# Two-block network with mixers, routed experts, attention, pooling and state-space layers

A Trainium2 kernel in Tile, and a series of changes to it. Each change is traced through the code, then its result is given.

The kernel keeps the activations of 256 positions in SBUF as eight chunks of 128 features, in `self.x`, and runs a first block of two mixer and expert layers and then a second block with attention, feed-forward, pooling and state-space layers. TensorE multiplies weights and activations that are split into a high and a low part, three matmuls per product in `mm3`, and accumulates in PSUM banks drawn from tagged rings. Weights stream by DMA into the `raw` ring and are split into the `wh` and `wl` rings by ScalarE with VectorE or GpSimd. Python generators such as `ada`, `head` and `state` interleave independent work in code order, where `fill` advances `ada` and `turn` advances `state` one step at a time. Tile derives all semaphores from the accesses to each tile, and a tile takes over a ring slot only when the earlier holder's last access is done.

## The inputs

The reference program's inputs, by name, type and shape:

~~~text
x: float32 [1, 256, 1024]
c: float32 [1, 1024]
ctx: float32 [1, 256, 1024]
c_ctx: float32 [1024]
w_ada: float32 [2, 1024, 6144]
b_ada: float32 [2, 6144]
g_mix: float32 [2, 1024]
g_ffn: float32 [2, 1024]
w_in: float32 [2, 1024, 2576]
conv_w: float32 [2, 31, 512]
conv_b: float32 [2, 512]
conv_ln_g: float32 [2, 512]
conv_ln_b: float32 [2, 512]
ssd_conv_w: float32 [2, 5, 1024]
ssd_conv_b: float32 [2, 1024]
dt_bias: float32 [2, 2, 8]
a_log: float32 [2, 2, 8]
d_skip: float32 [2, 8]
ssd_norm_g: float32 [2, 512]
w_out: float32 [2, 1024, 1024]
w_router_group: float32 [2, 1024, 4]
b_router_group: float32 [2, 4]
w_router_expert: float32 [2, 1024, 16]
b_router_expert: float32 [2, 16]
w_gate: float32 [2, 16, 1024, 256]
w_up: float32 [2, 16, 1024, 256]
w_down: float32 [2, 16, 256, 1024]
g_final: float32 [1024]
mix_norm_g_2: float32 [4, 1024]
ffn_norm_g_2: float32 [4, 1024]
final_norm_g_2: float32 [1024]
fox_w_in_2: float32 [2, 1024, 3088]
fox_b_f_2: float32 [2, 16]
fox_w_out_2: float32 [2, 1024, 1024]
s5_w_in_2: float32 [1, 1024, 1024]
s5_a_re_2: float32 [1, 64, 64]
s5_a_im_2: float32 [1, 64, 64]
s5_log_dt_2: float32 [1, 64]
s5_b_re_2: float32 [1, 64, 64, 16]
s5_b_im_2: float32 [1, 64, 64, 16]
s5_c_re_2: float32 [1, 64, 16, 64]
s5_c_im_2: float32 [1, 64, 16, 64]
s5_d_2: float32 [1, 1024]
s5_w_glu_2: float32 [1, 1024, 2048]
pool_w_2: float32 [1, 4, 256, 256]
pool_b_2: float32 [1, 1024]
pool_scale_2: float32 [1, 1024]
ffn_w_gate_up_2: float32 [4, 1024, 5632]
ffn_w_down_2: float32 [4, 2816, 1024]
~~~

## The kernel

This version passes the check below. Parts that the changes do not touch are left out, as marked.

~~~python
from contextlib import ExitStack
import concourse.bass as bass
import concourse.tile as tile
from concourse import mybir
from concourse._compat import with_exitstack
F32 = mybir.dt.float32
F32R = mybir.dt.float32r
I32 = mybir.dt.int32
BF16 = mybir.dt.bfloat16
AF = mybir.ActivationFunctionType
ALU = mybir.AluOpType
AX = mybir.AxisListType
PSUM = bass.MemoryType.PSUM
P = 128
D = 1024
KC = D // P
T = 256
EPS = 1e-6
LN_EPS = 1e-5
N_EXP = 16
class Net:
    def __init__(self, ctx, tc, inp, out):
        self.ctx, self.tc, self.nc, self.i, self.out = ctx, tc, tc.nc, inp, out
        self.cp = ctx.enter_context(tc.tile_pool(name="consts", bufs=1))
        self.x = self.cp.tile([P, KC, T], F32, name="x")
        self.dp = ctx.enter_context(tc.tile_pool(name="scratch", bufs=1, space=bass.MemoryType.DRAM))
    def mm(self, out, a, b, start, stop):
        self.nc.tensor.matmul(out, a, b, start=start, stop=stop, skip_group_check=True)
    def mm3(self, out, wh, wl, xh, xl, start, stop):
        self.mm(out, wh, xh, start, False)
        self.mm(out, wh, xl, False, False)
        self.mm(out, wl, xh, False, stop)
    def split(self, hi, lo, src, lo_eng=None):
        self.nc.scalar.activation(hi, src, AF.Copy)
        (lo_eng or self.nc.vector).tensor_tensor(lo, src, hi.bitcast(F32), op=ALU.subtract)
    def wpool(self, c, raw, w):
        self.wp = c.enter_context(self.tc.tile_pool(name="weights", bufs=1))
        self.wbufs = raw, w
    def raw(self, src, a, n):
        r = self.wp.tile([P, a, n], F32, name="raw", tag="raw", bufs=self.wbufs[0])
        self.nc.sync.dma_start(r, src)
        return r
    def piece(self, src, shape, lo_eng=None, pool=None, n=2):
        p, n = (pool, n) if pool else (self.wp, self.wbufs[1])
        wh = p.tile([P] + shape, F32R, name="wh", tag="wh", bufs=n)
        wl = p.tile([P] + shape, F32R, name="wl", tag="wl", bufs=n)
        self.split(wh, wl, src, lo_eng)
        return wh, wl
    def consts(self):
        nc, cp = self.nc, self.cp
        jp = cp.tile([P, P], I32, name="jp")
        nc.gpsimd.iota(jp, pattern=[[1, P]], base=0, channel_multiplier=-1)
        def mask(dst, op):
            nc.vector.tensor_scalar(dst, jp, 0.0, None, op0=op)
        self.ident = cp.tile([P, P], F32, name="ident")
        mask(self.ident, ALU.is_equal)
        self.ones = cp.tile([P, P], F32, name="ones")
        nc.vector.memset(self.ones, 1.0)
        cp = self.c1p
        self.MA = cp.tile([P, 4, P], F32, name="MA")
# ... lines 61 to 63 left out
        self.GT = cp.tile([P, P], F32, name="GT")
        mask(self.GT, ALU.is_lt)
        self.LT = cp.tile([P, P], F32, name="LT")
        mask(self.LT, ALU.is_gt)
        self.LTb = cp.tile([P, P], BF16, name="LTb")
        nc.vector.tensor_copy(self.LTb, self.LT)
        self.onesb = cp.tile([P, P], BF16, name="onesb")
        nc.vector.memset(self.onesb, 1.0)
        self.identb = self.cp.tile([P, P], BF16, name="identb")
        nc.vector.tensor_copy(self.identb, self.ident)
        self.cm4 = cp.tile([P, 4, P], BF16, name="cm4")
        for q in range(4):
            nc.vector.tensor_scalar(self.cm4[:, q], self.LT if q > 1 else self.GT, -1e30, None, op0=ALU.mult)
        self.cmask = self.cp.tile([P, 2, P], BF16, name="cmask")
# ... lines 78 to 80 left out
        self.eps = self.cp.tile([P, 2], F32, name="eps")
        nc.vector.memset(self.eps[:, 0:1], EPS)
        nc.vector.memset(self.eps[:, 1:2], LN_EPS)
        self.pick = self.cp.tile([P, 16], F32R, name="pick")
# ... lines 85 to 87 left out
        self.rsn = [cp.tile([P, 2 * T], F32, name="rs1"), self.cp.tile([P, T], F32, name="rs2")]
    def columns(self, name, parts, q):
        nc = self.nc
        n = sum(r for _, r in parts)
        t = self.tmp.tile([n, P], F32, name="colraw", tag="colraw", bufs=2)
# ... lines 93 to 96 left out
        ps = self.pm.tile([P, n], F32, name="colps", tag="mm")
        nc.tensor.transpose(ps, t, self.ident[:n, :n])
        o = self.c1p.tile([P, n], F32, name=name)
        nc.vector.tensor_copy(o, ps)
        return o
    def rstd(self, r, ps, n, eps=0):
        self.nc.scalar.activation(r, ps, AF.Sqrt, bias=self.eps[:, eps:eps + 1], scale=1.0 / n)
        self.nc.vector.reciprocal(r, r)
    def block1(self):
        nc, tc, i = self.nc, self.tc, self.i
        with ExitStack() as c1:
            self.wpool(c1, 5, 3)
            self.c1p = c1.enter_context(tc.tile_pool(name="consts1", bufs=1))
            self.consts()
            self.big = c1.enter_context(tc.tile_pool(name="big", bufs=1))
            self.hs = [self.x, self.big.tile([P, KC, T], F32, name="hc")]
            self.AD = [self.c1p.tile([P, 48, 2], F32, name=f"AD{l}") for l in range(2)]
            self.A = [self.c1p.tile([P, 2, KC, 2], F32, name=f"A{l}") for l in range(2)]
            self.PV = [None, None]
            self.adag = [self.ada(0), self.ada(1)]
            for l in range(2):
                with ExitStack() as c2:
                    self.tmp = c2.enter_context(tc.tile_pool(name="tmp", bufs=1))
                    self.pm = c2.enter_context(tc.tile_pool(name="pm", bufs=8, space=PSUM))
                    self.mmtag, self.t2b = "mm", 5
                    if l == 0:
                        self.load_x()
                    self.mixer(l)
                self.moe(l, 96 if l else 128)
    def load_x(self):
        nc, i = self.nc, self.i
        c16 = self.tmp.tile([16, P], F32, name="c16")
        nc.scalar.dma_start(c16[0:8], i["c"].rearrange("a (k p) -> (a k) p", p=P))
        nc.scalar.dma_start(c16[8:16], i["c_ctx"].rearrange("(k p) -> k p", p=P))
        ps = self.pm.tile([P, 16], F32, name="c16p", tag="mm")
        nc.tensor.transpose(ps, c16, self.ident[:16, :16])
        sc = self.tmp.tile([P, 16], F32, name="silc")
        nc.scalar.activation(sc, ps, AF.Silu)
        self.sc4 = self.c1p.tile([P, KC, 4], F32R, name="sc4")
        src = sc.rearrange("p (s k) -> p k s", s=2)
        nc.vector.tensor_copy(self.sc4[:, :, 0:2], src)
        nc.vector.tensor_tensor(self.sc4[:, :, 2:4], src, self.sc4[:, :, 0:2].bitcast(F32), op=ALU.subtract)
        self.fill(1)
        xr = []
        for s, name in enumerate(("x", "ctx")):
            xr.append(self.raw(i[name].rearrange("a (j p) d -> p (a j) d", p=P), 2, D))
        self.params(0, nc.scalar)
        self.fill(1)
        self.ssq_begin(2)
        for k in range(KC):
            ps = self.pm.tile([P, 4, P], F32, name="xps", tag="mm")
# ... lines 148 to 150 left out
            for s in range(2):
                (nc.scalar.copy if s else nc.vector.tensor_copy)(self.hs[s][:, k], ps[:, 2 * s:2 * s + 2].rearrange("p j t -> p (j t)"))
            self.ssq_add(k)
            if k % 4 == 3:
                self.fill(1)
        self.ssq_end()
        self.fill(4)
    def params(self, l, q):
        i = self.i
# ... lines 160 to 170 left out
        dsk = cp.tile([P, 4], F32, name=f"dsk{l}")
# ... lines 172 to 174 left out
        dtb = cp.tile([P, 16], F32, name=f"dtb{l}")
        q.dma_start(dtb, i["dt_bias"][l].rearrange("(a d) h -> a (d h)", a=1).broadcast_to([P, 16]))
        al = cp.tile([P, 16], F32, name=f"al{l}")
# ... lines 178 to 180 left out
    def ada(self, l):
        nc, i = self.nc, self.i
        w = i["w_ada"][l].rearrange("(k p) n -> p k n", p=P)
        AD, A = self.AD[l], self.A[l]
        for b in range(3):
            rows = self.c1p.tile([P, 4, P], F32, name="adar", tag="adar", bufs=1)
            nc.gpsimd.memset(rows, 0.0)
            for a in range(4):
                g = 4 * b + a
                ps = self.pm.tile([4, 512], F32, name="adaps", tag=self.mmtag)
                for half in range(2):
                    r = self.raw(w[:, 4 * half:4 * half + 4, 512 * g:512 * g + 512], 4, 512)
                    for q in range(2):
                        wh, wl = self.piece(r[:, 2 * q:2 * q + 2], [2, 512], None if l == 0 and b == 0 else nc.gpsimd)
                        for kk in range(2):
                            k = 4 * half + 2 * q + kk
                            self.mm(ps, self.sc4[:, k], wh[:, kk], k == 0, False)
                            self.mm(ps, self.sc4[:, k], wl[:, kk], False, k == 7)
                    if half == 0:
                        yield
                nc.scalar.activation(rows[32 * a:32 * a + 4], ps.rearrange("p (j n) -> p j n", j=4), AF.Copy)
                if a < 3:
                    yield
            pv = self.PV[l]
            pt = self.pm.tile([P, 4, P], F32, name="adat", tag=self.mmtag)
            for j in range(4):
                nc.tensor.transpose(pt[:, j], rows[:, j], self.ident)
            pt = pt.rearrange("p j (a r) -> p a j r", r=32)
            sl = slice(16 * b, 16 * b + 16)
            o = AD[:, sl].rearrange("p (a j) s -> p a j s", j=4)
            for a in range(4):
                nc.vector.tensor_tensor(o[:, a], pt[:, a, :, 0:2], pv["b_ada"][:, 16 * b + 4 * a:16 * b + 4 * a + 4, None].to_broadcast([P, 4, 2]), op=ALU.add)
            nc.vector.tensor_tensor(o, o, pt[:, :, :, 2:4], op=ALU.add)
            if b != 1:
                n, at, gn = (0, 8, "g_mix") if b == 0 else (1, 32, "g_ffn")
                nc.vector.scalar_tensor_tensor(A[:, n], AD[:, at:at + 8], 1.0, pv[gn][:, :, None].to_broadcast([P, 8, 2]),
                                               op0=ALU.add, op1=ALU.mult)
            yield
    def fill(self, n):
        for _ in range(n):
            for g in self.adag:
                if next(g, self) is not self:
                    break
    def vec(self, l, v, k, s):
        return self.AD[l][:, 8 * v + k, s:s + 1]
    def ssq_begin(self, streams):
        self.ssq, self.ssn = self.pm.tile([P, streams * T], F32, name="ssq", tag="mm"), streams
    def ssq_add(self, k):
        n = self.ssn * T
        sq = self.tmp.tile([P, n], F32, name="sq", tag="t2", bufs=self.t2b)
        for s in range(self.ssn):
            self.nc.scalar.activation(sq[:, s * T:s * T + T], self.hs[s][:, k], AF.Square)
        self.mm(self.ssq, self.ones, sq, k == 0, k == KC - 1)
    def ssq_end(self):
        r = self.rs1 = self.rsn[0][:, :2 * T] if self.ssn == 2 else self.rsn[1]
        self.nc.scalar.activation(r, self.ssq, AF.Sqrt, bias=self.eps[:, 0:1], scale=1.0 / D)
        self.nc.vector.reciprocal(r, r)
    def modulated(self, l, which, streams, out_f=None, each=None):
# ... lines 239 to 243 left out
        for k in range(KC):
            t = self.tmp.tile([P, n], F32, name="nrm", tag="t2", bufs=self.t2b)
            f = self.tmp.tile([P, n], F32, name="nrmf", tag="t2", bufs=self.t2b) if out_f is None else out_f[:, k, :n]
# ... lines 247 to 255 left out
    def b16(self, name, dt=F32R, shape=None):
        return self.big.tile(shape or [P, KC, 2 * T], dt, name=name, tag="b16", bufs=5)
    def mixer(self, l):
        nc, i = self.nc, self.i
        last = l == 1
        NS = 1 if last else 2
        NX = T * NS
        win = i["w_in"][l].rearrange("(k p) n -> p k n", p=P)
        wdr = self.raw(win[:, :, 2560:2576], KC, 16)
        wd = self.wp.tile([P, KC, 32], F32R, name="wd32", tag="wh", bufs=self.wbufs[1])
# ... lines 266 to 268 left out
        p0 = [self.pm.tile([P, NX], F32, name="proj", tag="mm") for _ in range(2)]
        pt = self.pm.tile([32, 4 * P], F32, name="tmw", tag="mm")
        def first(k, xh, xl):
            self.mm(pt, wd[:, k], xh[:, k], k == 0, False)
            self.mm(pt, wd[:, k], xl[:, k], False, k == KC - 1)
            for q in range(2):
                self.mm3(p0[q], w0[q][0][:, k], w0[q][1][:, k], xh[:, k, :NX], xl[:, k, :NX], k == 0, k == KC - 1)
# ... lines 276 to 278 left out
        dt = self.tmp.tile([P, 4, 16], F32, name="dt")
        dta = self.tmp.tile([P, 4, 16], F32, name="dta")
        bc = lambda t: t[:, None, :].to_broadcast([P, 4, 16])
        a = self.tmp.tile([P, 16], F32, name="aneg")
# ... lines 283 to 288 left out
        def proj(wh, wl, n):
            ps = self.pm.tile([P, n], F32, name="proj", tag="mm")
            for k in range(KC):
                self.mm3(ps, wh[:, k], wl[:, k], xh[:, k, :n], xl[:, k, :n], k == 0, k == KC - 1)
            return ps
        cz = self.b16("cz", F32)
        convs = []
        def conv(n):
            while n and convs:
                if next(convs[0], self) is self:
                    convs.pop(0)
                else:
                    n -= 1
        def step(n):
            conv(n)
            if not last:
                self.fill(1)
# ... lines 306 to 333 left out
        ssq = self.pm.tile([P, NX], F32, name="ssq", tag="mm")
# ... lines 335 to 337 left out
        r = self.tmp.tile([P, NX], F32, name="rstd", tag="rstd", bufs=1)
# ... lines 339 to 343 left out
        def wout(m, k0, k1):
            if k0 == 0:
                if m % 2 == 0:
                    ws["raw"] = self.raw(wo[:, :, P * m:P * m + 256], KC, 256)
                ws[m] = self.piece(ws["raw"][:, :, m % 2 * P:m % 2 * P + P], [KC, P])
                ps[m] = self.pm.tile([P, NX], F32, name="wout", tag="mm")
            for k in range(k0, k1):
                self.mm3(ps[m], ws[m][0][:, k], ws[m][1][:, k], mh[:, k, :NX], ml[:, k, :NX], k == 0, k == KC - 1)
# ... lines 352 to 367 left out
    def turned(self, ps, n, TC, pm, tmp, tag):
        nc = self.nc
        o = tmp.tile([2 * n, TC * P], F32, name="tmo", tag="t2", bufs=self.t2b)
        nc.scalar.copy(o, ps)
        pt = pm.tile([P, TC, 2 * n], F32, name="tmt", tag=tag)
        for j in range(TC):
            nc.tensor.transpose(pt[:, j], o[:, j * P:j * P + P], self.ident[:2 * n, :2 * n])
        return pt
    def softplus(self, out, x, shape, pool=None):
        nc = self.nc
        t = lambda n: (pool or self.tmp).tile([x.shape[0]] + shape, F32, name=n, tag=n, bufs=1)
# ... lines 379 to 390 left out
    def gated(self, c, pu, pg, NS):
        nc = self.nc
        sg = self.tmp.tile([P, NS * T], F32, name="sg", tag="t2", bufs=self.t2b)
        nc.scalar.activation(sg, pg, AF.Sigmoid)
        vp = self.tmp.tile([P, 376 if c < 2 else T], F32, name="vp", tag="vp" if c < 2 else "vq", bufs=2)
# ... lines 396 to 404 left out
        if NS == 2:
            vc = self.tmp.tile([P, T + 30], F32, name="vc", tag="vc", bufs=4)
# ... lines 407 to 438 left out
    def conv5(self, l, c, ps, xbc, ns):
        nc, pv = self.nc, self.PV[l]
        xr = self.tmp.tile([P, ns, T + 4], F32, name="xr", tag="t2", bufs=self.t2b)
# ... lines 442 to 444 left out
        y = self.tmp.tile([P, ns, T], F32, name="c5", tag="t2", bufs=self.t2b)
# ... lines 446 to 450 left out
    def conv_norm(self, l, cz, NX):
        nc, pv = self.nc, self.PV[l]
        t = lambda n: self.tmp.tile([P, NX], F32, name=n, tag="t2", bufs=self.t2b)
        pm = self.pm.tile([P, NX], F32, name="mu", tag="mm")
# ... lines 455 to 461 left out
        ps = self.pm.tile([P, NX], F32, name="ssq", tag="mm")
# ... lines 463 to 469 left out
        r = self.tmp.tile([P, NX], F32, name="rstd", tag="rstd", bufs=1)
# ... lines 471 to 477 left out
    def decays(self, dta, NS):
        nc, tmp, pm = self.nc, self.tmp, self.pm
        def parts(t, src):
            nc.gpsimd.memset(t.bitcast(F32), 0.0)
            nc.scalar.activation(t[0:16], src, AF.Copy)
            nc.vector.tensor_tensor(t[32:48], src, t[0:16].bitcast(F32), op=ALU.subtract)
        rows = []
        for s in range(NS):
            pr = pm.tile([16, 2, 2, P], F32, name="pr", tag="mm")
            for j in range(2):
                self.mm(pr[:, j], dta[:, 2 * s + j], self.MA[:, 0:4:3], j == 0, j == 1)
            rows.append(tmp.tile([P, 2, 2, P], F32R, name="rt", tag="rt", bufs=2))
            parts(rows[s], pr)
        pf = pm.tile([16, 2, T], F32, name="pf", tag="mm")
# ... lines 492 to 495 left out
        ef = tmp.tile([16, 2, T], F32, name="ef", tag="t2", bufs=self.t2b)
        nc.scalar.activation(ef, pf, AF.Exp)
        erow = tmp.tile([P, 2, T], F32R, name="erow")
        parts(erow, ef)
        pc = pm.tile([P, 2, 2, 4, 8], F32, name="pc", tag="mm")
# ... lines 501 to 503 left out
        cols = tmp.tile([P, 2, 2, 4, 8], F32, name="dcol")
# ... lines 505 to 507 left out
    def scaled(self, j, xbc, xdt, dt):
        nc = self.nc
        hd = lambda t: t.rearrange("p (h d) -> p h d", d=64)
        pt = self.pm.tile([P, 512], F32, name="ptx", tag="mm")
        for c in range(4):
            nc.tensor.transpose(pt[:, c * P:c * P + P], xbc[:, c, j * P:j * P + P], self.ident)
        for d in range(2):
            nc.vector.tensor_tensor(hd(xdt[:, 2 * j + d]), hd(pt), dt[:, j, 8 * d:8 * d + 8, None].to_broadcast([P, 8, 64]), op=ALU.mult)
    def ssd(self, l, xbc, xdt, cz, dt, dta, rows, NS, ssq, conv, cnorm):
# ... lines 517 to 525 left out
        def states():
            pw = pm.tile([P, 2, 16], F32, name="pw", tag="mm")
# ... lines 528 to 533 left out
            wst = tmp.tile([P, 2, 16], F32, name="wst")
# ... lines 535 to 537 left out
            for j in (2, 3):
                pt = pm.tile([P, 512], F32, name="ptx", tag="mm")
# ... lines 540 to 544 left out
                pb = pm.tile([P, 2, P], F32, name="ptb", tag="mm")
                for g in range(2):
                    nc.tensor.transpose(pb[:, g], xbc[:, 4 + g, js], self.ident)
                nc.scalar.activation(bt[:, j - 2], pb, AF.Copy)
                yield
            for d in range(2):
                ph = pm.tile([P, 512], F32, name="ph", tag="mm")
                for g in range(2):
                    gs = slice(g * T, g * T + T)
                    for j in range(2):
                        self.mm(ph[:, gs], bt[:, j, g], xw[:, j, d, gs], j == 0 and g == 0, j == 1)
                nc.scalar.activation(h0[:, d], ph, AF.Copy)
                yield
        def finish(s, c):
            sl = slice(s * T, s * T + T)
            y = xbc[:, c, sl]
            nc.gpsimd.tensor_tensor(y, y, cz[:, 4 + c, sl], op=ALU.mult)
            sq = tmp.tile([P, T], F32, name="sq", tag="t2", bufs=self.t2b)
            nc.scalar.activation(sq, y, AF.Square)
            return lambda: self.mm(ssq[:, sl], self.ones, sq, c == 0 and s == NS - 1, c == 3)
        def carry(c):
            y, cT = xbc[:, c, 0:T], xbc[:, 6 + c // 2, 0:T]
            pz = pm.tile([P, 2, T], F32, name="pz", tag="mm")
            eA = tmp.tile([P, 2, T], F32, name="eA", tag="t2", bufs=self.t2b)
            for e in range(2):
                pA = pm.tile([P, 2, T], F32, name="pA", tag="mm")
                for d in range(2):
                    h = 8 * d + 2 * c + e
                    self.mm(pA[:, d], self.pick[:, h:h + 1].to_broadcast([P, P]), erow[:, d], d == 0, d == 1)
                hs = slice(64 * e, 64 * e + 64)
                nc.scalar.activation(eA[hs], pA[hs], AF.Copy)
            for d in range(2):
                self.mm(pz[:, d], h0[:, d, c * P:c * P + P], cT, d == 0, d == 1)
            nc.vector.tensor_tensor(eA, eA, pz, op=ALU.mult)
            nc.gpsimd.tensor_tensor(y, y, eA[:, 0], op=ALU.add)
            nc.gpsimd.tensor_tensor(y, y, eA[:, 1], op=ALU.add)
        pgs, pys, later = {}, {}, []
        def head(n, s, c, e):
            h = 2 * c + e
            E = es[:, n % 4]
            L = pm.tile([P, 4, P], F32, name="L", tag="mm")
            if c % 2 == 0 and e == 0:
                pg = pgs[s, c // 2] = pm.tile([P, 4, P], F32, name="pg", tag="mm")
                for j in range(2):
                    self.mm(pg[:, 2 * j:2 * j + 2], xbc[:, 4 + c // 2, s * T + j * P:s * T + j * P + P], xbc[:, 6 + c // 2, s * T:s * T + T], j == 0, j == 1)
            for d in range(2):
                self.mm(L[:, 2 * d:2 * d + 2], self.pick[:, 8 * d + h:8 * d + h + 1].to_broadcast([P, P]), RT[s][:, :, d], d == 0, False)
            exp = lambda o, b, q, d, j: nc.scalar.activation(E[:, o], L[:, b], AF.Exp, bias=cols[:, q, d, 2 * s + j, h:h + 1])
            exp(1, 1, 1, 0, 0)
            exp(2, 2, 1, 1, 1)
            yield
            self.mm(L, self.identb, self.cm4, False, True)
            for o, b, d, j in ((0, 0, 0, 0), (3, 3, 1, 1), (4, 2, 1, 0), (5, 1, 0, 1)):
                exp(o, b, 0, d, j)
# ... lines 599 to 602 left out
            if e == 0:
                pys[s, c] = pm.tile([P, T], F32, name="py", tag="mm")
# ... lines 605 to 611 left out
            if e:
                y = xbc[:, c, s * T:s * T + T]
                nc.vector.scalar_tensor_tensor(y, y, pv["dsk"][:, c:c + 1], py, op0=ALU.mult, op1=ALU.add)
                later.append((s, c))
        live, n, before = [], 0, states()
        todo = [(s, c, e) for s in reversed(range(NS)) for c in range(4) for e in range(2)]
        half = len(todo) // 2
        sums = []
        while todo or live or later:
            if todo:
                live.insert(0, head(n, *todo.pop(0)))
            live = [g for g in live if next(g, self) is not self]
            while sums:
                sums.pop(0)()
            if next(before, self) is self and later:
                s, c = later.pop(0)
                if s == 0:
                    carry(c)
                sums.append(finish(s, c))
            if n < half:
                conv(8)
            elif n == half:
                conv(1000)
            else:
                next(cnorm, None)
            if l == 0 and n % 2 and n < 16:
                self.fill(1)
            n += 1
        for f in sums:
# ... lines 641 to 643 left out
    def moe(self, l, cap):
        nc, tc, i = self.nc, self.tc, self.i
        NS = 2 if l == 0 else 1
        NT, TC = NS * T, 2 * NS
        FAR = 1 << 20
        with ExitStack() as c2:
            self.t2b = 3
            tmp = self.tmp = c2.enter_context(tc.tile_pool(name="etmp", bufs=1))
            dr = c2.enter_context(tc.tile_pool(name="edram", bufs=1, space=bass.MemoryType.DRAM))
            td = dr.tile([NT, D], F32, name="td")
            yd = dr.tile([2 * NT, D], F32, name="yd")
            od = dr.tile([NT, N_EXP], I32, name="od")
            wd = dr.tile([NT, N_EXP], F32, name="wd")
            pe = self.pm = c2.enter_context(tc.tile_pool(name="pe", bufs=1, space=PSUM))
# ... lines 658 to 667 left out
            def gather(e):
                gidx, _, _ = self.slot[e // 4]
                t = xy[:, e % 2]
                nc.gpsimd.indirect_dma_start(
                    out=t[:cap], out_offset=None, in_=td, in_offset=bass.IndirectOffsetOnAxis(ap=gidx[:cap, e % 4:e % 4 + 1], axis=0),
                    bounds_check=NT - 1, oob_is_err=False)
# ... lines 674 to 686 left out
            with tc.If(over > 0):
                with tc.For_i(0, N_EXP, 1) as e:
                    oc = tmp.tile([P, TC], I32, name="oc")
                    wc = tmp.tile([P, TC], F32, name="wc")
# ... lines 691 to 698 left out
    def gathered(self, t, o, cap, pe):
        nc = self.nc
        gh, gl = o[:, 0], o[:, 1]
        for b in range(2):
            px = pe.tile([P, 4, P], F32, name="px", bufs=2)
# ... lines 704 to 709 left out
    def expert(self, xh, xl, n, wg, wu, wd, wcol, sidx, yd, NT, tmp, pe, y):
# ... lines 711 to 713 left out
        gu = pe.tile([P, 2, 256], F32, name="gu", bufs=2)
# ... lines 715 to 722 left out
        hid = tmp.tile([P, 256], F32, name="hid", bufs=2)
        nc.scalar.activation(hid[:n], gu[:n, 0], AF.Silu)
        nc.vector.tensor_tensor(hid[:n], hid[:n], gu[:n, 1], op=ALU.mult)
        ph = pe.tile([P, 2, P], F32, name="ph", bufs=1)
        for f in range(2):
            nc.tensor.transpose(ph[:, f, :n], hid[:n, f * P:f * P + P], self.ident[:n, :n])
        hh = tmp.tile([P, 2, P], F32R, name="hh", bufs=2)
        hl = tmp.tile([P, 2, P], F32R, name="hl", bufs=2)
        self.split(hh[:, :, :n], hl[:, :, :n], ph[:, :, :n])
        py = pe.tile([P, 2, 512], F32, name="py", bufs=1)
# ... lines 733 to 742 left out
    def first_max(self, v, n, tmp, shape):
        nc = self.nc
        m = tmp.tile([P] + shape[:-1], F32, name=n + "m")
        o = tmp.tile([P] + shape, F32, name=n + "o")
        o1 = tmp.tile([P] + shape[:-1], F32, name=n + "1")
# ... lines 748 to 754 left out
    def route(self, l, NS, NT, TC, td, tmp, pr):
        nc, i = self.nc, self.i
        if l == 0:
            self.desc = self.c1p.tile([P, 4], F32, name="desc")
            for q in range(4):
                nc.vector.memset(self.desc[:, q:q + 1], float(4 - q))
        wr = tmp.tile([P, KC, 20], F32, name="wr")
        nc.gpsimd.dma_start(wr[:, :, 0:4], i["w_router_group"][l].rearrange("(k p) n -> p k n", p=P))
        nc.gpsimd.dma_start(wr[:, :, 4:20], i["w_router_expert"][l].rearrange("(k p) n -> p k n", p=P))
        br = tmp.tile([P, 20], F32, name="br")
        nc.gpsimd.dma_start(br[:, 0:4], i["b_router_group"][l].rearrange("(a n) -> a n", a=1).broadcast_to([P, 4]))
        nc.gpsimd.dma_start(br[:, 4:20], i["b_router_expert"][l].rearrange("(a n) -> a n", a=1).broadcast_to([P, 16]))
        wrs = tmp.tile([P, KC, 40], F32R, name="wrs")
# ... lines 768 to 770 left out
        pl = pr.tile([40, TC * P], F32, name="tmw", tag="gu", bufs=2)
        def each(k, xh, xl):
            pt = pr.tile([P, TC, P], F32, name="xt", tag="px", bufs=2)
            for j in range(TC):
                nc.tensor.transpose(pt[:, j], f[:, k, j * P:j * P + P], self.ident)
            (nc.vector.tensor_copy if k % 2 else nc.scalar.copy)(tt[:, :, k * P:k * P + P], pt)
            self.mm(pl, wrs[:, k], xh[:, k, :NT], k == 0, False)
            self.mm(pl, wrs[:, k], xl[:, k, :NT], False, k == KC - 1)
# ... lines 779 to 782 left out
        if l == 0:
            self.fill(4)
        lg = tmp.tile([P, TC, 20], F32, name="lg")
        nc.vector.tensor_tensor(lg, pl[:, :, 0:20], br[:, None, :].to_broadcast([P, TC, 20]), op=ALU.add)
        nc.vector.tensor_tensor(lg, lg, pl[:, :, 20:40], op=ALU.add)
        t1 = lambda n: tmp.tile([P, TC], F32, name=n)
        t4 = lambda n: tmp.tile([P, TC, 4], F32, name=n)
        t16 = lambda n: tmp.tile([P, TC, 16], F32, name=n)
        b4 = lambda t: t[:, :, None].to_broadcast([P, TC, 4])
        def softmax(v, m, name):
            e, s = t4(name + "e"), t1(name + "s")
            nc.vector.tensor_tensor(e, v, b4(m), op=ALU.subtract)
            nc.scalar.activation(e, e, AF.Exp)
            nc.vector.tensor_reduce(s, e, axis=AX.X, op=ALU.add)
            nc.vector.reciprocal(s, s)
            return e, s
        g = lg[:, :, 0:4]
# ... lines 800 to 802 left out
        q16 = lambda t: t.rearrange("p j (g e) -> p j g e", g=4)
        o44 = og[:, :, :, None].to_broadcast([P, TC, 4, 4])
        nc.vector.tensor_tensor(q16(x16), q16(lg[:, :, 4:20]), o44, op=ALU.mult)
        el = t4("el")
# ... lines 807 to 829 left out
        selb = tmp.tile([P, TC, 16], BF16, name="selb")
        nc.vector.tensor_copy(selb, sel)
        pp = pr.tile([P, TC, 16], F32, name="pp", tag="ps")
# ... lines 833 to 841 left out
    def slots(self, cap, TC, pos, sel, comb, kk, tmp, pr, FAR):
        nc = self.nc
        G = N_EXP // 4
        c = tmp.tile([P, TC, N_EXP, 7], BF16, name="rc")
        ip = tmp.tile([P, 1], I32, name="ip")
# ... lines 847 to 852 left out
        rest = tmp.tile([P, TC, N_EXP], F32, name="rest")
# ... lines 854 to 858 left out
        pm = tmp.tile([P, TC, N_EXP], F32, name="pm1")
        nc.vector.scalar_tensor_tensor(pm, pos, 1.0, sel, op0=ALU.add, op1=ALU.mult)
        nc.vector.tensor_scalar(pm, pm, 1.0, None, op0=ALU.subtract)
        sl = tmp.tile([P, P], I32, name="sli")
        nc.gpsimd.iota(sl, pattern=[[1, P]], base=0, channel_multiplier=0)
        slf = tmp.tile([P, P], F32, name="slf")
        nc.gpsimd.tensor_copy(slf, sl)
        self.slot = []
        for g in range(4):
            gs = slice(G * g, G * g + G)
            oh = tmp.tile([P, TC, G, P], BF16, name="oh")
# ... lines 870 to 872 left out
            ps = pr.tile([P, G, 7], F32, name="pslot", tag="ps")
# ... lines 874 to 876 left out
            v = tmp.tile([P, G, 7], F32, name=f"slv{g}")
            nc.vector.tensor_copy(v, ps)
            t = lambda n, dt=F32: tmp.tile([P, G], dt, name=f"{n}{g}")
# ... lines 880 to 890 left out
    def overflow(self, cap, TC, pos, sel, comb, kk, tmp, pr, od, wd, FAR):
        nc = self.nc
        t16 = lambda n: tmp.tile([P, TC, N_EXP], F32, name=n)
# ... lines 894 to 896 left out
        n1 = tmp.tile([P, 1], F32, name="ovn")
        nc.vector.tensor_reduce(n1, o, axis=AX.XY, op=ALU.add)
        pn = pr.tile([P, 1], F32, name="pn", tag="ps")
        self.mm(pn, self.ones, n1, True, True)
        cnt = tmp.tile([P, 1], I32, name="cnt")
        nc.vector.tensor_copy(cnt, pn)
        row = tmp.tile([P, TC], I32, name="ovi")
# ... lines 904 to 907 left out
        ri = tmp.tile([P, TC, N_EXP], I32, name="ovri")
# ... lines 909 to 912 left out
    def combine(self, l, NS, TC, yd, tmp, pe):
# ... lines 914 to 916 left out
        self.ssq, self.ssn = pe.tile([P, NS * T], F32, name="ssq", tag="gu", bufs=2), NS
        for j in range(TC):
# ... lines 919 to 924 left out
            for b in range(2):
                px = pe.tile([P, 4, P], F32, name="px", bufs=2)
# ... lines 927 to 934 left out
                sq = tmp.tile([P, 4, P], F32, name="sq", tag="t2", bufs=self.t2b)
# ... lines 936 to 939 left out
    def block2(self):
        nc, tc, i = self.nc, self.tc, self.i
        with ExitStack() as c1:
            self.wpool(c1, 5, 3)
            self.b8p = c1.enter_context(tc.tile_pool(name="b8", bufs=1))
            self.tmp = c1.enter_context(tc.tile_pool(name="tmp2", bufs=1))
            self.pm = c1.enter_context(tc.tile_pool(name="pm2", bufs=1, space=PSUM))
# ... lines 947 to 949 left out
            with tc.tile_pool(name="s5p", bufs=1) as self.sp:
# ... lines 951 to 954 left out
            with tc.tile_pool(name="s5c", bufs=1) as sp:
                with tc.tile_pool(name="s5u", bufs=1) as su:
                    self.s5_table(sp, su)
                    self.ffn(0, self.V["mix"][1])
                with tc.tile_pool(name="s5t", bufs=1) as st:
                    self.s5(st, self.V["ffn"][1])
            with tc.tile_pool(name="cnt", bufs=1) as ct:
# ... lines 962 to 968 left out
    def bank(self, shape, dt=F32):
        return self.pm.tile(shape, dt, name="mm", tag="mm", bufs=8)
    def acc(self):
        b = [self.bank([P, 2, T]) for _ in range(KC // 2)]
        return [b[m // 2][:, m % 2] for m in range(KC)]
    def b8(self, name, dt=F32R):
        return self.b8p.tile([P, KC, T], dt, name=name, tag="b8", bufs=4)
    def columns2(self, parts, pool):
        nc = self.nc
        n = sum(r for _, r in parts)
        t = self.tmp.tile([n, P], F32, name="colraw", tag="colraw", bufs=1)
# ... lines 980 to 985 left out
        o = pool.tile([P, n], F32, name="cols")
        nc.vector.tensor_copy(o, ps)
        return o
    def setup2(self):
# ... lines 990 to 995 left out
        self.bf = self.cp.tile([16, 2], F32, name="bf")
        for j in range(2):
            nc.gpsimd.dma_start(self.bf[:, j:j + 1], i["fox_b_f_2"][j].rearrange("(h a) -> h a", a=1))
    def enter2(self):
        nc = self.nc
        for k in range(KC):
            nc.vector.scalar_tensor_tensor(self.x[:, k], self.x[:, k], self.V["g1"][:, k:k + 1], self.rs1, op0=ALU.mult, op1=ALU.mult)
    def square(self, ps, c, k):
        sq = self.tmp.tile([P, T], F32, name="sq", tag="sq", bufs=2)
        self.nc.scalar.activation(sq, c, AF.Square)
        self.mm(ps, self.ones, sq, k == 0, k == KC - 1)
    def rstd2(self, ps):
        r = self.tmp.tile([P, T], F32, name="rstd", tag="rstd", bufs=2)
        self.nc.scalar.activation(r, ps, AF.Sqrt, bias=self.eps[:, 0:1], scale=1.0 / D)
        self.nc.vector.reciprocal(r, r)
        return r
    def prep_begin(self, g):
        self.g = g
        if g is not None:
            self.gh, self.gl = self.b8("gh"), self.b8("gl")
        self.ssq = self.bank([P, T])
    def prep(self, k):
        nc = self.nc
        x = self.x[:, k]
        if self.g is not None:
            s = self.g[:, k:k + 1]
            nc.scalar.activation(self.gh[:, k], x, AF.Copy, scale=s)
            nc.vector.scalar_tensor_tensor(self.gl[:, k], x, s, self.gh[:, k].bitcast(F32), op0=ALU.mult, op1=ALU.subtract)
        self.square(self.ssq, x, k)
    def prep_end(self):
        self.rs = self.rstd2(self.ssq)
    def prep_all(self, x, g):
        self.prep_begin(g)
        for k in range(KC):
            self.prep(k)
        self.prep_end()
    def residual(self, src, g, last=False):
        self.prep_begin(g)
        for m in range(KC):
            self.nc.vector.tensor_tensor(self.x[:, m], self.x[:, m], src(m), op=ALU.add)
            self.prep(m)
        self.prep_end()
    def ffn(self, l, gnext):
# ... lines 1039 to 1041 left out
        FF = wd.shape[1] * P
        gh, gl, rs = self.gh, self.gl, self.rs
        acc = self.acc()
        with self.tc.tile_pool(name="ffn", bufs=1) as fp:
            self.ffn_body(fp, w, wd, FF, acc, gh, gl, rs)
        self.residual(lambda m: acc[m], gnext)
    def ffn_body(self, fp, w, wd, FF, acc, gh, gl, rs):
        nc = self.nc
        down = None
        for c in range(FF // 256):
            r = [self.raw(w[:, :, q * FF + 256 * c:q * FF + 256 * c + 256], KC, 256) for q in range(2)]
            rd = self.raw(wd[:, 2 * c:2 * c + 2], 2, D)
            for s in range(2):
# ... lines 1055 to 1060 left out
                t = fp.tile([P, 2, T], F32, name="ft", tag="ft", bufs=2)
                nc.vector.tensor_tensor(t, gu, rs[:, None, :].to_broadcast([P, 2, T]), op=ALU.mult)
                nc.scalar.activation(t[:, 0], t[:, 0], AF.Silu)
                a = fp.tile([P, T], F32, name="fa", tag="fa", bufs=2)
                nc.vector.tensor_tensor(a, t[:, 0], t[:, 1], op=ALU.mult)
                ah = fp.tile([P, T], F32R, name="fh", tag="fh", bufs=2)
                al = fp.tile([P, T], F32R, name="fl", tag="fl", bufs=2)
# ... lines 1068 to 1072 left out
    def ffn_down(self, acc, f, last, dh, dl, ah, al):
        for m in range(KC):
            ms = slice(m * P, m * P + P)
            self.mm3(acc[m], dh[:, ms], dl[:, ms], ah, al, f == 0 and m % 2 == 0, f == last)
    def linear(self, w, src_h, src_l, emit):
        n = w.shape[2]
        kc = w.shape[1]
        for a in range(n // 256):
            r = self.raw(w[:, :, 256 * a:256 * a + 256], kc, 256)
            for b in range(2):
                wh, wl = self.piece(r[:, :, b * P:b * P + P], [kc, P])
                ps = self.bank([P, T])
                for k in range(kc):
                    self.mm3(ps, wh[:, k], wl[:, k], src_h[:, k], src_l[:, k], k == 0, k == kc - 1)
                emit(2 * a + b, ps)
    def fox(self, j, gnext, aside=None):
        aside = aside or (lambda: None)
        with self.tc.tile_pool(name="fox", bufs=1) as fp:
            oh, ol = self.fox_body(j, fp, aside)
        self.linear_residual(self.i["fox_w_out_2"][j].rearrange("(k p) n -> p k n", p=P), oh, ol, gnext)
    def fox_body(self, j, fp, aside):
# ... lines 1094 to 1096 left out
        t = lambda n, shape, bufs=2, dt=F32: fp.tile(shape, dt, name=n, tag="fox_" + n, bufs=bufs)
# ... lines 1098 to 1158 left out
    def linear_residual(self, w, sh, sl, gnext):
        self.prep_begin(gnext)
        def emit(m, ps):
            self.nc.vector.tensor_tensor(self.x[:, m], self.x[:, m], ps, op=ALU.add)
            self.prep(m)
        self.linear(w, sh, sl, emit)
        self.prep_end()
    def heads(self, c, qk, v, c48, oh, ol, t):
        nc = self.nc
        ps = []
        for e in range(2):
            h = 2 * c + e
            es = slice(64 * e, 64 * e + 64)
            L = self.bank([P, 3, P])
# ... lines 1173 to 1186 left out
            nc.vector.tensor_scalar(p[:, 1:3], p[:, 1:3], s[:, 1:2], None, op0=ALU.mult)
            ps.append(p)
        yield
        pts = []
        for e in range(2):
            pT = self.bank([P, 3, P])
            for q in range(3):
                nc.tensor.transpose(pT[:, q], ps[e][:, q], self.ident)
            pt = t("pt", [P, 3, P], 3)
            (nc.vector.tensor_copy if e else nc.scalar.copy)(pt, pT)
            pts.append(pt)
        yield
        po = self.bank([P, T])
        for e in range(2):
            vs = slice(128 * c + 64 * e, 128 * c + 64 * e + 64)
            o = po[64 * e:64 * e + 64]
            self.mm(o, v[:, 0, vs], pts[e][:, 0:2].rearrange("p a b -> p (a b)"), True, False)
            self.mm(o[:, P:T], v[:, 1, vs], pts[e][:, 2], False, True)
        self.split(oh[:, c], ol[:, c], po)
    def counts(self, ct):
        nc = self.nc
        it = ct.tile([P, T], I32, name="it")
        nc.gpsimd.iota(it, pattern=[[1, T]], base=1, channel_multiplier=0)
        self.ic = ct.tile([P, 4, T], F32, name="ic")
        for gi in range(4):
            nc.vector.tensor_copy(self.ic[:, gi], it)
            nc.vector.tensor_scalar(self.ic[:, gi], self.ic[:, gi], float(2 << gi), None, op0=ALU.min)
            nc.vector.reciprocal(self.ic[:, gi], self.ic[:, gi])
        self.pbs = ct.tile([P, KC], F32, name="pbs")
        nc.vector.tensor_tensor(self.pbs, self.V["pb"], self.V["ps"], op=ALU.mult)
    def pool_layer(self, g, gnext):
        with self.tc.tile_pool(name="pool", bufs=1) as fp:
            self.pool_body(g, gnext, fp)
    def pool_body(self, g, gnext, fp):
        nc, i, x = self.nc, self.i, self.x
        W = T + 16
        t = lambda n, shape, bufs=2, dt=F32: fp.tile(shape, dt, name=n, tag="pl_" + n, bufs=bufs)
        wp = i["pool_w_2"][0]
        self_rs = self.rs
        self.prep_begin(gnext)
        for gi in range(4):
            ic = self.ic[:, gi]
            r = self.raw(wp[gi].rearrange("(k p) n -> p k n", p=P), 2, 256)
            wh, wl = self.piece(r, [2, 256])
            h = t("h", [P, 2, W])
            nc.gpsimd.memset(h[:, :, 0:16], 0.0)
            for q in range(2):
                k = 2 * gi + q
                nc.vector.scalar_tensor_tensor(h[:, q, 16:], x[:, k], g[:, k:k + 1], self_rs, op0=ALU.mult, op1=ALU.mult)
            s = h
# ... lines 1237 to 1257 left out
    def s5_setup(self):
        nc, i = self.nc, self.i
        v = nc.vector
        NS = 32
        sp = self.sp
        arena, at = sp.tile([P, 4096], F32, name="s5a"), [0]
        def take(*shape):
            n = 1
            for q in shape:
                n *= q
            o = arena[:, at[0]:at[0] + n]
            at[0] += n
            return o if len(shape) == 1 else o.rearrange("p (s c) -> p s c", c=shape[-1])
# ... lines 1271 to 1279 left out
        self.s5r = r = self.cp.tile([P, NS], F32, name="s5r")
# ... lines 1281 to 1289 left out
        it = sp.tile([P, 16], I32, name="it16")
        nc.gpsimd.iota(it, pattern=[[1, 16]], base=0, channel_multiplier=0)
        n16 = sp.tile([P, 16], F32, name="n16")
        v.tensor_copy(n16, it)
        cs = sp.tile([P, 2, 2, NS, 16], F32, name="s5cs")
# ... lines 1295 to 1332 left out
        self.csd = self.dp.tile([P, 2048], F32, name="csd")
        nc.gpsimd.dma_start(self.csd, cs.rearrange("p a q s c -> p (a q s c)"))
        self.bcd = self.dp.tile([KC, P, 4, P], F32, name="bcd")
        bct = sp.tile([P, KC, 4, P], F32, name="s5bc")
        fb = lambda t: t[:, :, None].to_broadcast([P, NS, 16])
        pads = [take(KC, P), sp.tile([P, KC, P], F32, name="pad2")]
        def turned(pad, q, scale):
            for m in range(0, KC, 4):
                ps = self.bank([P, 4, P])
                for b in range(4):
                    nc.tensor.transpose(ps[:, b], pad[:, m + b], self.ident)
                nc.scalar.activation(bct[:, m:m + 4, q], ps, AF.Copy, scale=scale)
                yield
# ... lines 1346 to 1369 left out
    def s5_table(self, sp, su):
        nc = self.nc
        NS = 32
        csd = self.csd.rearrange("p (a s c) -> p a s c", a=4, s=NS)
        self.tab = sp.tile([P, NS, 2, T], F32, name="s5tab")
        g = nc.gpsimd
        for s in range(NS):
            if s % 8 == 0:
                cs = su.tile([P, 4, 8, 16], F32, name="cs8", tag="cs8", bufs=2)
# ... lines 1379 to 1383 left out
            u = su.tile([P, 16, 16], F32, name="tabu", tag="tabu", bufs=1)
# ... lines 1385 to 1387 left out
            u = su.tile([P, 16, 16], F32, name="tabu", tag="tabu", bufs=1)
# ... lines 1389 to 1411 left out
    def s5(self, st, gnext):
# ... lines 1413 to 1415 left out
        t = lambda n, shape, bufs=2, dt=F32: st.tile(shape, dt, name=n, tag="s5_" + n, bufs=bufs)
        yh, yl = self.b8("yh"), self.b8("yl")
        y = self.acc()
        us, bcs = {}, {}
        live = []
        def state(m, a):
            s = 4 * m + a
            r = slice(32 * a, 32 * a + 32)
            tab, bc = self.tab[:, s], bcs[m]
            bu = self.bank([P, 2, T])
            for q in range(2):
                self.mm(bu[:, q], bc[r, q], us[m][r], q == 0, q == 1)
            A, B, Z = t("A", [P, 2, T], 3), t("B", [P, 2, T], 3), t("Z", [P, 2, T], 2)
            nc.vector.tensor_tensor(A, bu, tab, op=ALU.mult)
            nc.vector.tensor_tensor(B[:, 0], bu[:, 0], tab[:, 1], op=ALU.mult)
            nc.vector.tensor_tensor(B[:, 1], bu[:, 1], tab[:, 0], op=ALU.mult)
            nc.gpsimd.tensor_tensor(Z[:, 0], A[:, 0], A[:, 1], op=ALU.add)
            nc.gpsimd.tensor_tensor(Z[:, 1], B[:, 1], B[:, 0], op=ALU.subtract)
            yield
            rr = self.s5r[:, s:s + 1].to_broadcast([P, T])
            for q in range(2):
                nc.vector.tensor_tensor_scan(Z[:, q], rr, Z[:, q], 0.0, ALU.mult, ALU.add)
            A, B = t("A", [P, 2, T], 3), t("B", [P, 2, T], 3)
            nc.vector.tensor_tensor(A, Z, tab, op=ALU.mult)
            nc.vector.tensor_tensor(B[:, 0], Z[:, 0], tab[:, 1], op=ALU.mult)
            nc.vector.tensor_tensor(B[:, 1], Z[:, 1], tab[:, 0], op=ALU.mult)
            nc.gpsimd.tensor_tensor(A[:, 0], A[:, 0], A[:, 1], op=ALU.subtract)
            nc.gpsimd.tensor_tensor(B[:, 0], B[:, 0], B[:, 1], op=ALU.add)
            yield
            self.mm(y[m][r], bc[:, 2, r], A[:, 0], True, False)
            self.mm(y[m][r], bc[:, 3, r], B[:, 0], False, True)
            if a == 3:
                yy = t("yy", [P, T])
                nc.vector.scalar_tensor_tensor(yy, us[m], self.V["d"][:, m:m + 1], y[m], op0=ALU.mult, op1=ALU.add)
                nc.scalar.activation(yy, yy, AF.Gelu_apprx_tanh)
                self.split(yh[:, m], yl[:, m], yy)
        def turn():
            live[:] = [g for g in live if next(g, self) is not self]
        def emit(m, ps):
            us[m] = t("u", [P, T], 3)
            bcs[m] = t("bc", [P, 4, P], 2)
            nc.gpsimd.dma_start(bcs[m], self.bcd[m])
            nc.vector.tensor_tensor(us[m], ps, rs, op=ALU.mult)
            if m:
                for a in range(4):
                    live.append(state(m - 1, a))
                    turn()
        self.linear(w, self.gh, self.gl, emit)
        for a in range(4):
            live.append(state(KC - 1, a))
            turn()
        while live:
            turn()
        wg = i["s5_w_glu_2"][0].rearrange("(k p) n -> p k n", p=P)
        self.prep_begin(gnext)
        for a in range(4):
            rv = [self.raw(wg[:, :, q * D + 256 * a:q * D + 256 * a + 256], KC, 256) for q in range(2)]
            for b in range(2):
                m = 2 * a + b
                ps = []
                for q in range(2):
                    wh, wl = self.piece(rv[q][:, :, b * P:b * P + P], [KC, P])
                    p = self.bank([P, T])
                    for k in range(KC):
                        self.mm3(p, wh[:, k], wl[:, k], yh[:, k], yl[:, k], k == 0, k == KC - 1)
                    ps.append(p)
                g = t("g", [P, T])
                nc.scalar.activation(g, ps[1], AF.Sigmoid)
# ... lines 1484 to 1487 left out
    def finish(self):
# ... lines 1489 to 1491 left out
        for k in range(KC):
            y = self.tmp.tile([P, T], F32, name="finy", tag="sq", bufs=2)
# ... lines 1494 to 1500 left out
def tile_kernel(ctx: ExitStack, tc: tile.TileContext, inp, out):
    net = Net(ctx, tc, inp, out)
    net.block1()
    net.block2()
def kernel(**inputs):
# ... lines 1506 to 1510 left out
    for name, value in inputs.items():
        a = np.ascontiguousarray(value)
        arrays["in_" + name] = a
        aps[name] = nc.dram_tensor("in_" + name, a.shape, mybir.dt.from_np(a.dtype), kind="ExternalInput").ap()
    out = nc.dram_tensor("out", (1, T, D), F32, kind="ExternalOutput").ap()
# ... lines 1516 to 1520 left out
~~~

## The check

Each version is built for the chip and then run in the instruction-level simulator with its race detector on. The run must end, and the outputs must be finite and agree with the reference within bounds. A version can fail by a data race (a PSUM bank conflict among them), a semaphore race, a deadlock, NaN or inf, wrong values, a read of memory that it has not written, or a refusal by the build. The simulator fills memory that was never written with NaN and refuses most reads of bytes that still belong to an earlier tile. Tile gives a tile its slot at its first write; tiles of one tag take their slots in the order in which the code first writes them, while other ready work may be reordered; a deadlock over slots is found when the kernel is built.

## Change 1, to the kernel above

~~~diff
--- before.py
+++ after.py
@@ -1449,21 +1449,27 @@
                 nc.vector.scalar_tensor_tensor(yy, us[m], self.V["d"][:, m:m + 1], y[m], op0=ALU.mult, op1=ALU.add)
                 nc.scalar.activation(yy, yy, AF.Gelu_apprx_tanh)
                 self.split(yh[:, m], yl[:, m], yy)
-        def turn():
-            live[:] = [g for g in live if next(g, self) is not self]
-        def emit(m, ps):
-            us[m] = t("u", [P, T], 3)
-            bcs[m] = t("bc", [P, 4, P], 2)
-            nc.gpsimd.dma_start(bcs[m], self.bcd[m])
-            nc.vector.tensor_tensor(us[m], ps, rs, op=ALU.mult)
-            if m:
-                for a in range(4):
-                    live.append(state(m - 1, a))
-                    turn()
-        self.linear(w, self.gh, self.gl, emit)
-        for a in range(4):
-            live.append(state(KC - 1, a))
-            turn()
+        def turn(*new):
+            live[:] = [g for g in [*new, *live] if next(g, self) is not self]
+        raw = None
+        for m in range(KC + 1):
+            if m < KC:
+                if m % 2 == 0:
+                    raw = self.raw(w[:, :, P * m:P * m + 256], KC, 256)
+                wh, wl = self.piece(raw[:, :, m % 2 * P:m % 2 * P + P], [KC, P])
+                us[m] = t("u", [P, T], 3)
+                bcs[m] = t("bc", [P, 5, P], 2)
+                nc.sync.dma_start(bcs[m][:, 0:4], self.bcd[m])
+                nc.scalar.activation(bcs[m][:, 4], bcs[m][:, 2], AF.Copy, scale=-1.0)
+                ps = self.bank([P, T])
+            for a in range(4):
+                if m < KC:
+                    for k in (2 * a, 2 * a + 1):
+                        self.mm3(ps, wh[:, k], wl[:, k], self.gh[:, k], self.gl[:, k], k == 0, k == KC - 1)
+                if m:
+                    turn(state(m - 1, a))
+            if m < KC:
+                nc.vector.tensor_tensor(us[m], ps, rs, op=ALU.mult)
         while live:
             turn()
         wg = i["s5_w_glu_2"][0].rearrange("(k p) n -> p k n", p=P)
~~~

The change replaces the call to `linear` in `s5` with an inline loop that interleaves each projection's matmuls with `state` steps, advances new states first, and adds a negated fifth slice to `bcs[m]`, now loaded from `nc.sync`. Two things are to be checked: whether the two `bc` slots free in time for `bcs[m]`, and whether the `A`, `B` and `Z` rings suffice under the new order of first writes.

`bc` has two slots, so the load of `bcs[m]` takes over the slot of `bcs[m - 2]`. A `state` takes three steps, one per `turn`, and its third multiplies with `bc[:, 2, r]` and `bc[:, 3, r]`. `state(m - 2, 3)` starts in the last turn of pass `m - 1`, so that third step comes in the second turn of pass `m`, after the load in the code. Getting there needs `bcs[m - 2]` and, by ring order, the first step of `state(m - 1, 0)`, which reads `bcs[m - 1]` and `us[m - 1]`. `bcs[m]` feeds its first matmul in pass `m + 1`. The load waits and no circle closes.

Number the states i. Turn i writes the first `A` of state i, then the second `A` of state i-1, and then reads the second `A` of state i-2. With three slots these writes reuse the second `A` of i-3 and the first `A` of i-1, both last read in turn i-1. `B` follows the same sequence. `Z` of state i reuses that of i-2, last read in turn i-1. These three rings suffice. The three `u` slots do too: `us[m]` is written after the turns of pass `m`, and `us[m - 3]` is last read in pass `m - 1`. Of the eight `mm` banks, in code order at most one projection bank, one `y` bank and one `bu` bank are open at a time.

Verdict: it passes the check.

Result: the version passed the check.

## Change 2, on top of change 1

~~~diff
--- before.py
+++ after.py
@@ -1437,13 +1437,11 @@
                 nc.vector.tensor_tensor_scan(Z[:, q], rr, Z[:, q], 0.0, ALU.mult, ALU.add)
             A, B = t("A", [P, 2, T], 3), t("B", [P, 2, T], 3)
             nc.vector.tensor_tensor(A, Z, tab, op=ALU.mult)
-            nc.vector.tensor_tensor(B[:, 0], Z[:, 0], tab[:, 1], op=ALU.mult)
-            nc.vector.tensor_tensor(B[:, 1], Z[:, 1], tab[:, 0], op=ALU.mult)
-            nc.gpsimd.tensor_tensor(A[:, 0], A[:, 0], A[:, 1], op=ALU.subtract)
-            nc.gpsimd.tensor_tensor(B[:, 0], B[:, 0], B[:, 1], op=ALU.add)
+            nc.gpsimd.tensor_tensor(B[:, 0], Z[:, 0], tab[:, 1], op=ALU.mult)
+            nc.gpsimd.tensor_tensor(B[:, 1], Z[:, 1], tab[:, 0], op=ALU.mult)
             yield
-            self.mm(y[m][r], bc[:, 2, r], A[:, 0], True, False)
-            self.mm(y[m][r], bc[:, 3, r], B[:, 0], False, True)
+            for q, v in ((2, A[:, 0]), (4, A[:, 1]), (3, B[:, 0]), (3, B[:, 1])):
+                self.mm(y[m][r], bc[:, q, r], v, q == 2, q == 3)
             if a == 3:
                 yy = t("yy", [P, T])
                 nc.vector.scalar_tensor_tensor(yy, us[m], self.V["d"][:, m:m + 1], y[m], op0=ALU.mult, op1=ALU.add)
~~~

The change moves two products of `state` from VectorE to GpSimd and replaces the two GpSimd combinations before the output with four matmuls accumulating into `y[m][r]`. Two things are to be checked: whether slices 2, 4, 3 and 3 of `bc` reproduce the former difference and sum, and whether the start and stop flags keep all four terms in a bank that `y` shares between two values of `m`.

`bcs[m][:, 4]` is written by `nc.scalar.activation(bcs[m][:, 4], bcs[m][:, 2], AF.Copy, scale=-1.0)`, so slice 4 is minus slice 2. The four products are slice 2 with `A[:, 0]`, slice 4 with `A[:, 1]`, and slice 3 with `B[:, 0]` and with `B[:, 1]`. Their sum is slice 2 times `A[:, 0]` minus `A[:, 1]`, plus slice 3 times `B[:, 0]` plus `B[:, 1]`, the former terms. The moved products read `Z` and `self.tab`, both in SBUF, which GpSimd can reach.

`acc` makes `[P, 2, T]` F32 tiles of 2 KiB, one bank for two values of `m`; `r` covers 32 partitions, one quadrant. Start is set only for `q == 2`, the first matmul. It clears that quadrant's written-bits and overwrites its 256 columns, and the other three add. Stop is set on the third as well as the fourth. The Trainium skill's page on PSUM states that `last_mm` leaves the bits set, so the fourth still adds.

No `yield` divides the four. The start for an odd `m` clears bits of the even half, whose sum for that quadrant is complete, and leaves its data.

Verdict: it passes the check.

Result: the version passed the check.

## Change 3, to the kernel above

~~~diff
--- before.py
+++ after.py
@@ -1205,13 +1205,15 @@
         self.split(oh[:, c], ol[:, c], po)
     def counts(self, ct):
         nc = self.nc
-        it = ct.tile([P, T], I32, name="it")
-        nc.gpsimd.iota(it, pattern=[[1, T]], base=1, channel_multiplier=0)
+        it = ct.tile([P, 16], I32, name="it")
+        nc.gpsimd.iota(it, pattern=[[1, 16]], base=1, channel_multiplier=0)
         self.ic = ct.tile([P, 4, T], F32, name="ic")
         for gi in range(4):
-            nc.vector.tensor_copy(self.ic[:, gi], it)
-            nc.vector.tensor_scalar(self.ic[:, gi], self.ic[:, gi], float(2 << gi), None, op0=ALU.min)
-            nc.vector.reciprocal(self.ic[:, gi], self.ic[:, gi])
+            nc.gpsimd.memset(self.ic[:, gi, 16:], 1.0 / (2 << gi))
+            c = self.ic[:, gi, 0:16]
+            nc.gpsimd.tensor_copy(c, it)
+            nc.vector.tensor_scalar(c, c, float(2 << gi), None, op0=ALU.min)
+            nc.vector.reciprocal(c, c)
         self.pbs = ct.tile([P, KC], F32, name="pbs")
         nc.vector.tensor_tensor(self.pbs, self.V["pb"], self.V["ps"], op=ALU.mult)
     def pool_layer(self, g, gnext):
~~~

The change computes only the first 16 columns of each row of `self.ic` from the iota and fills the remaining columns with a constant by `memset`. Two things are to be checked: whether the clipped count equals `2 << gi` from column 16 onward for every `gi`, and whether the GpSimd and VectorE writes cover all of `self.ic` in the required order before `pool_body` reads it.

The iota has `base=1` and 16 columns, so `it` holds 1 to 16 and column t stands for count t+1. Column 16 stands for 17. The limits `2 << gi` are 2, 4, 8 and 16, so from column 16 onward the minimum is the limit for every `gi`. The `memset` value `1.0 / (2 << gi)` is 1/2, 1/4, 1/8 or 1/16, each exact in fp32. The lower columns still pass through the minimum and the reciprocal, which covers every count from 1 to 16.

For each `gi`, `self.ic[:, gi, 16:]` is 240 columns and `c` is `self.ic[:, gi, 0:16]`; together they are the 256 columns of `T`, with no overlap. GpSimd writes `it` by iota and reads it in `tensor_copy`, which converts the integers to F32. VectorE then clips and inverts `c` in place, each instruction reading exactly the bytes it writes. These accesses share tiles `it` and `self.ic`, so Tile places the waits from iota to copy, copy to minimum, and minimum to reciprocal. Reads through `ic = self.ic[:, gi]` in `pool_body` depend on all writers, and no byte is left unwritten.

Verdict: it passes the check.

Result: the version passed the check.
